# A change to a kernel

A Trainium2 kernel in raw Bass. Each change is traced through the code before it is run; then its result is given, and at the end why.

## The inputs

From the reference program:

~~~python
D_MODEL = 1024
BATCH = 1
SEQ = 512
DEPTH = 1
HEAD_DIM = 64
DIFF_HEADS = 4
DIFF_V_DIM = 2 * HEAD_DIM
DSA_HEADS = 4
DSA_LATENT = 128
DSA_V_DIM = 64
IDX_HEADS = 8
IDX_DIM = 32
DSA_TOPK_MAX = 256
MOBA_HEADS = 4
MOBA_BLOCK = 256
MOBA_TOPK_MAX = 3
N_BUCKETS = 32
MAX_DISTANCE = 128
N_BIAS_HEADS = DIFF_HEADS + DSA_HEADS + MOBA_HEADS
D_FF = 4 * D_MODEL
Q_BLOCK = 128
MOBA_Q_CHUNK = 32
EPS = 1e-6
A_Q = DIFF_HEADS * 2 * HEAD_DIM
A_K = DIFF_HEADS * 2 * HEAD_DIM
A_V = DIFF_HEADS * DIFF_V_DIM
B_Q = DSA_HEADS * DSA_LATENT
B_KV = DSA_LATENT
B_IQ = IDX_HEADS * IDX_DIM
B_IK = IDX_DIM
B_IW = IDX_HEADS
C_QKV = MOBA_HEADS * HEAD_DIM
G_COLS = 3 * D_MODEL
SPLIT_SIZES = (A_Q, A_K, A_V, B_Q, B_KV, B_IQ, B_IK, B_IW, C_QKV, C_QKV, C_QKV, G_COLS)
IN_COLS = A_Q + A_K + A_V + B_Q + B_KV + B_IQ + B_IK + B_IW + 3 * C_QKV + G_COLS
DEPTH_2 = 2
DEEPNORM_ALPHA = (2 * DEPTH_2) ** 0.25
DEEPNORM_BETA = (8 * DEPTH_2) ** -0.25
LN_EPS = 1e-5
CONV_CH = D_MODEL
def setup_inputs(seed=0):
    out = dict(first_inputs(seed))
    for name, value in second_inputs(seed + 1).items():
        if name != "x":
            out[name + "_2"] = value
    return out
def setup_inputs(seed=0):
    import zlib
    import numpy as np
    out = dict(_drawn_inputs(seed))
    spreads = {}
    factors = {'norm_mix': 4.771,
     'gate_b': 8.0,
     'diff_subln': 7.499,
     'dsa_kv_norm': 8.0,
     'norm_mlp': 3.163,
     'even_conv_b_2': 8.0,
     'even_conv_ln_g_2': 8.0,
     'even_conv_ln_b_2': 8.0,
     'even_ssm_conv_b_2': 8.0,
     'even_d_skip_2': 8.0,
     'even_ssm_norm_g_2': 8.0,
     'odd_head_norm_g_2': 8.0}
    for name, (base, spread) in spreads.items():
        noise = np.random.default_rng([zlib.crc32(name.encode()), seed]).standard_normal(out[name].shape)
        drawn = base * np.exp(spread * noise) if base else spread * noise
        out[name] = __import__('jax').numpy.asarray(drawn.astype(out[name].dtype))
    for name, factor in factors.items():
        out[name] = (out[name] * factor).astype(out[name].dtype)
    return out
~~~

## The kernel

This version passes the check below. Parts that the changes do not touch are left out, as marked.

~~~python
import math
from contextlib import ExitStack
import numpy as np
import concourse.bass as bass
from concourse import mybir
F32 = mybir.dt.float32
F32R = mybir.dt.float32r
ALU = mybir.AluOpType
ACT = mybir.ActivationFunctionType
AX = mybir.AxisListType
P = 128
D = 1024
S = 512
KC = D // P
# ... lines 15 to 19 left out
IDX_HEADS = 8
IDX_DIM = 32
# ... lines 22 to 36 left out
CONV_W = 31
# ... lines 38 to 40 left out
XBC_C = XBC // P
EV_VAL, EV_GATE, EV_Z, EV_XBC, EV_DT = 0, D, 2 * D, 3 * D, 3 * D + XBC
# ... lines 43 to 57 left out
ADA_LATE = 40
# ... lines 59 to 64 stand in the diff
    half = BUCKETS // 2
# ... lines 66 to 84 left out
class Progress:
    def __init__(self, sem, name, known):
        self.sem, self.name, self.known = sem, name, known
        self.count, self.marks = 0, {}
    def up(self, *mark, by=1):
        self.count += by
        if mark:
            self.marks[mark] = self.count
        return by
    def at(self, *mark):
# ... lines 95 to 98 left out
    def wait_ge(self, progress, *mark):
        value = mark[0] if isinstance(mark[0], int) else progress.at(*mark)
        if value > self.seen.get(progress.name, 0):
            self.seen[progress.name] = value
            self.e.wait_ge(progress.sem, value)
class Ring:
    def __init__(self, name, bufs, rings, after=None):
        self.bufs, self.after, self.known = bufs, after, rings.known and rings.known[name]
        self.place, self.freed, self.n = {}, {}, 0
        self.holds, self.out, self.before = [None] * len(bufs), set(), {}
        self.progress = rings.progress
# ... lines 110 to 115 left out
        name, count = self.known["freed"][self.holds[i]]
# ... lines 117 to 123 left out
        name, count = self.known["freed"][key]
        return self.progress[name], count
    def hold(self, i, *key):
        progress, count = self.until(i)
        self.before[key] = progress.name, count
        self.holds[i], self.place[key] = key, i
        self.out.add(i)
    def held(self, *key):
        if self.known is None:
            return self.progress["pe"], 1
        name, count = self.known["before"][key]
        return self.progress[name], count
    def back(self, i):
        self.out.discard(i)
    def take(self, *key):
        while self.n % len(self.bufs) in self.out:
            self.n += 1
        i = self.n % len(self.bufs)
        self.n += 1
        freed = self.until(i)
        self.holds[i], self.place[key] = key, i
        return self.bufs[i], freed
    def of(self, *key):
        return self.bufs[0 if self.known is None else self.known["place"][key]]
    def free(self, progress, *key):
        self.freed[key] = progress.name, progress.count
# ... lines 150 to 153 left out
        self.progress, self.known, self.made = progress, known, {}
# ... lines 155 to 158 left out
        self.split, self.first, self.final, self.pair, self.apart = split, first, final, pair, apart
# ... lines 160 to 172 left out
def plan(A):
# ... lines 174 to 176 left out
    plans = {"ada first": ada[:16]}
# ... lines 178 to 212 left out
        plans[stage] = units[:-TAIL]
# ... lines 214 to 233 left out
    def memory(li):
        m = ("mem", li)
        return iter([Step(("memory", li), k) for k in range(0, KC, 2)]
                    + columns_of(("mv", li), A["xa_w_v_2"][li], 0, D, m, MEM)
                    + columns_of(("mk", li), A["xa_w_k_2"][li], 0, D, m, MEM))
    zs, kv = iter(columns_of("z", even, EV_Z, D, "X3")), memory(0)
    for st in STEPS:
        plans["scan", st] = [next(zs)] if st % 2 else []
    yout = iter(columns_of("yout", e_out[D:2 * D, :], 0, D, "y2", lead=True))
    plans["y lead"] = [next(yout) for _ in range(3)]
    plans["gated"] = [next(kv) for _ in range(2)]
# ... lines 245 to 253 stand in the diff
        plans[stage, "out first"] = units[:LEAD]
        plans[stage, "out"] = []
        for u in units[LEAD:]:
            plans[stage, "out"].append(u)
            if u.m >= len(units) // 2:
                plans[stage, "out"].append(next(kv))
        for k in range(KC):
            plans[stage, "norm", k] = [next(kv)]
        plans[stage, "kv"] = list(kv)
# ... lines 263 to 315 left out
def program(nc, A, out, schedule):
    ctx = ExitStack()
    with ctx:
        def sb(name, shape, dtype=F32):
            return ctx.enter_context(nc.sbuf_tensor(name, shape, dtype))
# ... lines 321 to 334 left out
        plans, units, unit_of = plan(A)
# ... lines 336 to 355 left out
        sq = sb("sq", [P, 2, S])
# ... lines 357 to 368 left out
        banks = [ctx.enter_context(nc.psum_tensor(f"ps{i}", [P, 512], F32)) for i in range(8)]
# ... lines 370 to 384 left out
        lin = Ring("lin", banks[0:4], rings)
# ... lines 386 to 388 left out
        att4 = Ring("att4", banks[4:8], rings)
        sq_rings = {}
        before = None
        EVEN_SQ = ("conv", "g0", "g1")
        for st in ("mix", "n0", "r0", "r1", "conv", "g0", "g1") + tuple((i, j) for i in (1, 2) for j in range(3)):
            if st not in EVEN_SQ[1:]:
                before = Ring(f"sq {st}", [sq[:, 0, :], sq[:, 1, :]], rings, after=before)
# ... lines 396 to 399 left out
        packs, _ = area(o1, 6, P)
# ... lines 401 to 409 left out
        for n, names in enumerate(pack_lists):
            at = 0
# ... lines 412 to 420 left out
        def columns(name, m, k):
            n, at, _ = col[name]
            return vec[:, n, at + m:at + m + k]
        def column(name, m=0):
            return columns(name, m, 1)
        def conv_tap(t, m):
            r = t * KC + m
            return vec[:, 3 + r // P, r % P:r % P + 1]
# ... lines 429 to 438 left out
        kv, o = area(o, NT, P)
# ... lines 440 to 447 left out
        bias, o = area(o, 12, S)
# ... lines 449 to 488 left out
        VALW = S + CONV_W - 1
        XW_ = S + SSM_CONV - 1
        o = 0
        val, o = area(o, KC, VALW)
        conv = val[:, :, 0:S]
        O_Z = o
        zT, o = area(o, KC, S)
        O_XBC = o
        xbc, o = area(o, XBC_C, S)
# ... lines 498 to 509 left out
        conv_q, o = area(o, S)
# ... lines 511 to 534 left out
        gv, o = area(o, NT, D)
# ... lines 536 to 551 left out
        ot, _ = area(0, NT, D)
# ... lines 553 to 558 left out
        stage_of = lambda u: RESIDUAL.get(u.name) or DEEPNORM[u.name]
        BLOCK_NORMS = tuple(DEEPNORM.values())
# ... lines 561 to 563 left out
            return lin, u.out, HALVES[half]
        BEFORE = {(1, 1): (1, 0), (1, 2): (1, 1), (2, 0): (1, 2), (2, 1): (2, 0), (2, 2): (2, 1)}
# ... lines 566 to 572 stand in the diff
        def splits_of():
            to, done = {}, -1
            for u in units:
                ahead = sum(v.split for v in units[u.n + 1:done + 1])
                while done < min(u.n + RAW_SLOTS - 1, len(units) - 1) and (done < u.n or ahead < SPLIT_AHEAD):
                    done += 1
                    ahead += done > u.n and units[done].split
                to[u.n] = done
            for name, us in plans.items():
                if name[-1] == "lead":
                    for u, v in zip(units[us[0].n - TAIL:us[0].n], us):
                        to[u.n] = v.n
                    to[us[0].n] = us[-1].n + 1
# ... lines 586 to 608 stand in the diff
                    return XH[:, k, :], XL[:, k, :]
# ... lines 610 to 620 left out
        def sync_program(e):
# ... lines 622 to 624 left out
            for name, _ in pack_lists[0]:
                n, at, rows = col[name]
                e.dma_start(packs[at:at + rows, n, :], pack_rows(name)).then_inc(d_pack[n].sem, d_pack[n].up("all", by=16))
            e.dma_start(lamb[0:BUCKETS, 0:12], A["rel_bias"]).then_inc(d_table.sem, d_table.up("table", by=16))
            e.dma_start(onehot, A["c_onehot"]).then_inc(d_onehot.sem, d_onehot.up("onehot", by=16))
            for u in units:
                if u.raw == RAW_SLOTS:
                    w.wait_ge(pe, "unit", u.room.n)
                if u.raw_before:
                    old = u.raw_before
                    if old.name == "ada" and of_ada(old) == "dve":
                        w.wait_ge(dve, "ada sum", old.m)
# ... lines 637 to 651 left out
        def tensor_program(e):
# ... lines 653 to 699 left out
            def lead_products(us, half, sums=None, sums_at=4):
                hs = HALVES[half]
                outs = [(lin.of(*u.out) if half else bank_of(u))[:, hs] for u in us]
                for k in range(KC):
                    for u, b in zip(us, outs):
                        hi, lo = chunks(high_flat(u), u.kc, u.cols), chunks(flat(u, 1), u.kc, u.cols)
                        xh, _ = chunk_of(u, k)
# ... lines 707 to 713 left out
                for u, b in zip(us, outs):
                    hi = chunks(high_flat(u), u.kc, u.cols)
                    for k in range(KC):
                        _, xl = chunk_of(u, k)
# ... lines 718 to 795 left out
            def run(stage):
                run_units(plans[stage])
            def run_units(steps):
                steps = list(steps)
                while steps:
                    u = steps.pop(0)
                    if isinstance(u, Step):
                        memory_turn(u.name[1], u.m)
                    elif u.name == "ada" and of_ada(u) == "pe":
                        ada_column(u, late_bank[0][:, u.m:u.m + 1])
                    elif u.name == "ada":
                        if u.m > 16:
                            ada_total(u.m - 1)
                    elif u.apart:
                        for half in range(2):
                            tail_products(u, half)
                    else:
                        group = [u, steps.pop(0)] if u.pair else [u]
                        products(group)
                        for v in group:
                            if v.name in TURNED:
                                flush()
                                turning.append(v)
# ... lines 819 to 942 left out
            def block_out(h):
                if h % 2 == 0:
                    _, freed = att_out.take("o", "c", h // 2)
# ... lines 946 to 1116 left out
            run("gated")
# ... lines 1118 to 1124 stand in the diff
            w.wait_ge(*freed)
            w.wait_ge(pool, "sums", "conv", KC - 2)
            e.matmul(m_sum[:, :], ones[:, :], acc_s, start=True, stop=False)
            w.wait_ge(pool, "sumq", "conv", KC - 2)
            e.matmul(q_sum[:, :], ones[:, :], conv_q, start=True, stop=False)
            w.wait_ge(act, "conv out", KC - 1)
            e.matmul(m_sum[:, :], ones[:, :], conv[:, KC - 1, :], start=False, stop=True).then_inc(pe.sem, pe.up("m", "conv"))
            w.wait_ge(act, "sq", "conv", KC - 1)
# ... lines 1133 to 1138 stand in the diff
            lin.back(3)
# ... lines 1140 to 1281 left out
        def scalar_program(e):
# ... lines 1283 to 1286 left out
            def copy(o, i, *mark, scale=1.0):
                return e.activation(o, i, ACT.Copy, scale=scale).then_inc(act.sem, act.up(*mark))
            def round_ahead(n):
                while rounded[0] <= split_to[n]:
                    u = units[rounded[0]]
                    rounded[0] += 1
                    if u.split:
                        w.wait_ge(d_raw[u.raw], "unit", u.n)
                        if u.room:
                            w.wait_ge(pe, "unit", u.room.n)
                        if u.high_before:
                            w.wait_ge(pe, "unit", u.high_before.n)
                        e.activation(high_flat(u), flat(u, 0), ACT.Copy).then_inc(act.sem, act.up("high", u.n))
            def flush():
                while turned:
# ... lines 1302 to 1306 left out
                    if u.name == "iw":
                        copy(iw, b[:, 0:32].rearrange("p (a b) -> p a b", a=NT), "iw",
                             scale=IDX_HEADS ** -0.5 * IDX_DIM ** -0.5)
# ... lines 1310 to 1328 left out
                    e.activation(acc_q, src, ACT.Square).then_inc(act.sem, act.up("sq", st, 0))
# ... lines 1330 to 1332 left out
                    e.activation(s, src, ACT.Square).then_inc(act.sem, act.up("sq", st, i))
# ... lines 1334 to 1346 left out
                e.activation(s[:, hs], hT[:, u.m, hs], ACT.Square).then_inc(act.sem, act.up("sq", st, u.m, half))
# ... lines 1348 to 1397 left out
            def evacuate(u):
# ... lines 1399 to 1418 left out
                elif name == "gate":
# ... lines 1420 to 1423 left out
                    e.activation(g, b, ACT.Tanh, bias=gbh[:, m:m + 1], scale=0.5).then_inc(act.sem, act.up("tanh", m))
# ... lines 1425 to 1436 left out
                elif name == "evg":
# ... lines 1438 to 1440 left out
                    e.activation(g, b, ACT.Tanh, scale=0.5).then_inc(act.sem, act.up("evg", m))
                    lin.free(act, *u.out)
                elif name == "xbc":
# ... lines 1444 to 1446 left out
                    w.wait_ge(pool, "scan zero")
# ... lines 1448 to 1454 stand in the diff
                    w.wait_ge(*freed)
                    w.wait_ge(pe, "unit", u.n)
                    e.activation(s, b, ACT.Tanh, scale=0.5).then_inc(act.sem, act.up("z tanh", m))
                elif name == "og":
# ... lines 1459 to 1463 left out
                    e.activation(sca[:, m % 2, :], b, ACT.Tanh, scale=0.5).then_inc(act.sem, act.up("og tanh", m))
            def xbc_half(m):
                b = lin.of("xbc", m)
                w.wait_ge(dve, "short conv", m)
                e.activation(xbc[:, m, :], b[:, :], ACT.Identity, bias=hb12[:, m:m + 1], scale=0.5).then_inc(
                    act.sem, act.up("xbc half", m))
                s, freed = sil.take("xbc", m)
                w.wait_ge(*freed)
                e.activation(s, b[:, :], ACT.Tanh, bias=hb12[:, m:m + 1], scale=0.5).then_inc(
                    act.sem, act.up("xbc tanh", m))
                lin.free(act, "xbc", m)
# ... lines 1475 to 1483 left out
            def run_steps(steps):
                steps = list(steps)
                while steps:
                    u = steps.pop(0)
                    if isinstance(u, Step):
                        if u.name != "ada end":
                            memory_part(u.name[1], u.m)
                        continue
                    round_ahead(u.n)
                    evacuate(u)
                    if u.pair:
                        evacuate(steps.pop(0))
            def run(stage):
                run_steps(plans[stage])
            e.dma_start(const[:, :], A["c_square"]).then_inc(d_const.sem, d_const.up("const", by=16))
            w.wait_ge(pool, "packs zero")
            for n in (1, 2):
                for name, _ in pack_lists[n]:
                    _, at, rows = col[name]
# ... lines 1503 to 1638 left out
            def modulated_high(k, half):
                hs = HALVES[half]
                w.wait_ge(dve, "scaled", 1, k, half)
                e.activation(XH[:, k, hs], mlp_in[:, k, hs], ACT.Identity, bias=shift(1, k), scale=1.0).then_inc(
                    act.sem, high_done("X2", k, half))
            half_norm("r0", plans["w_o", "tail"], plans[(0, "ff1"), "lead"], modulated_high)
            def mlp(st, biases=lambda n: None):
# ... lines 1646 to 1656 left out
                for u in plans[st, "ff2"]:
                    run_steps([u])
# ... lines 1659 to 1664 left out
            half_norm("r1", plans[(0, "ff2"), "tail"], plans["ev", "lead"], final_high)
# ... lines 1666 to 1691 stand in the diff
                e.activation(e_, e_, ACT.Exp).then_inc(act.sem, act.up("exp", key))
# ... lines 1693 to 1709 stand in the diff
                w.wait_ge(pe, "seg", st)
# ... lines 1711 to 1713 left out
                        w.wait_ge(dve, "de", st - 2)
# ... lines 1715 to 1720 stand in the diff
                    hd = st * 4 + j
                    e.activation(DEC[:, j, :], DEC[:, j, :], ACT.Exp, bias=nacs[:, hd:hd + 1]).then_inc(
                        act.sem, act.up("dec", st))
            def scan_groups(c, g):
# ... lines 1725 to 1729 left out
                copy(CB[:, g, :], b[:, P:2 * P], "cb", c, g)
                copy(BM[:, g, :], b[:, 0:P], "bm", c, g)
                lin.free(act, "bc", c, g)
            def group_square(g, j):
                w.wait_ge(dve, "yz", g * 4 + j)
                if j == 0:
                    e.activation(acc_q, xbc[:, g * 4, :], ACT.Square).then_inc(act.sem, act.up("sq", f"g{g}", 0))
                else:
                    s, freed = gate_ring.take("square", g, j)
                    w.wait_ge(*freed)
                    e.activation(s, xbc[:, g * 4 + j, :], ACT.Square).then_inc(act.sem, act.up("sq", f"g{g}", j))
            def group_high(m):
# ... lines 1742 to 1753 stand in the diff
                    scan_decay(st + 1)
                if st == STEPS[-2]:
# ... lines 1756 to 1758 left out
                elif c < NT - 1 and q4 == 2:
                    scan_groups(c + 1, 0)
                if st == STEPS[-1]:
# ... lines 1762 to 1768 stand in the diff
            group_high(0)
# ... lines 1770 to 1776 left out
            round_ahead(plans["y lead"][0].n)
# ... lines 1778 to 1781 left out
            run_steps(out_items[:2])
# ... lines 1783 to 1792 stand in the diff
            def conv_silu(k):
                w.wait_ge(dve, "norm", "conv", k)
                e.activation(conv[:, k, :], conv[:, k, :], ACT.Identity, bias=column("even_conv_ln_b_2", k)).then_inc(
# ... lines 1796 to 1799 left out
                e.activation(s, conv[:, k, :], ACT.Tanh, scale=0.5).then_inc(act.sem, act.up("u tanh", k))
            def conv_high(k):
                w.wait_ge(dve, "u", k)
                w.wait_ge(pe, *unit_mark("z", KC - 1))
                e.activation(XH[:, k, :], conv[:, k, :], ACT.Copy, scale=0.5).then_inc(act.sem, act.up("xh", "X4", k))
# ... lines 1805 to 1815 left out
            def layer_high(st):
                def high(k, half):
                    hs = HALVES[half]
                    w.wait_ge(dve, "norm", st, k, half)
                    e.activation(XH[:, k, hs], hT[:, k, hs], ACT.Identity, bias=ln_b(st, k), scale=1.0).then_inc(
# ... lines 1821 to 1834 left out
            def cross_attention(stage):
# ... lines 1836 to 1845 left out
                def cross_end(hd, qt):
                    if qt == 0:
                        _, freed = pt_ring[li].take(hd)
# ... lines 1849 to 1986 left out
        def vector_program(e):
# ... lines 1988 to 2009 left out
                    e.tensor_tensor(acc, acc, sq_rings[st].of(st, i), ALU.add).then_inc(dve.sem, dve.up("sumq", st, i))
# ... lines 2011 to 2040 left out
                    dve.sem, dve.up("sumq", st, u.m, half))
# ... lines 2042 to 2098 left out
            def low_done(x, k, half):
                dve.up("xl", x, k, half)
                if half:
                    dve.marks["xl", x, k] = dve.count
# ... lines 2103 to 2109 stand in the diff
                    w.wait_ge(dve, tapped[m])
                e.scalar_tensor_tensor(out=o, in0=val[:, m, t:t + S], scalar=conv_tap(t, m), in1=o,
                                       op0=ALU.mult, op1=ALU.add).then_inc(dve.sem, dve.up("conv", m))
                tapped[m] = dve.count
            def xbc_end(m):
                w.wait_ge(act, "xbc tanh", m)
                e.scalar_tensor_tensor(out=xbc[:, m, :], in0=sil.of("xbc", m), scalar=1.0, in1=xbc[:, m, :],
                                       op0=ALU.add, op1=ALU.mult).then_inc(dve.sem, dve.up("xbc", m))
                sil.free(dve, "xbc", m)
            def evacuate(u):
# ... lines 2120 to 2138 left out
                                           op0=ALU.mult, op1=ALU.add).then_inc(dve.sem, dve.up("yout", m))
# ... lines 2140 to 2148 left out
                elif name == "evv":
                    w.wait_ge(pe, "unit", u.n)
                    w.wait_ge(act, "evg", m)
                    w.wait_ge(pool, "scan zero")
                    e.scalar_tensor_tensor(out=val[:, m, CONV_W - 1:], in0=gate_ring.of("evg", m), scalar=1.0, in1=b[:, :],
                                           op0=ALU.add, op1=ALU.mult).then_inc(dve.sem, dve.up("val", m))
                    gate_ring.free(dve, "evg", m)
                    lin.free(dve, *u.out)
                elif name == "xbc":
                    tap = lambda j: column("even_ssm_conv_w_2", j * XBC_C + m)
                    r, more = raw_ring.of(m), list(slot_taps.get(("xbc", m), ()))
                    w.wait_ge(act, "short first", m)
                    last = None
                    for j in range(SSM_CONV - 1):
# ... lines 2163 to 2166 left out
                        e.scalar_tensor_tensor(out=b[:, :], in0=r[:, j:j + S], scalar=tap(j), in1=b[:, :],
# ... lines 2168 to 2174 stand in the diff
                    w.wait_ge(act, "z tanh", m)
                    e.scalar_tensor_tensor(out=zT[:, m, :], in0=s, scalar=1.0, in1=b[:, :], op0=ALU.add, op1=ALU.mult).then_inc(
# ... lines 2177 to 2179 left out
                elif name == "og":
# ... lines 2181 to 2184 left out
            def ada_sum(u):
# ... lines 2186 to 2192 left out
                for k in range(2, KC):
                    w.wait_ge(dve, dve.count - 1)
                    e.scalar_tensor_tensor(out=a[:, k % 2, :], in0=wt[:, k, :], scalar=cond[:, k, :], in1=a[:, k % 2, :],
                                           op0=ALU.mult, op1=ALU.add).then_inc(dve.sem, dve.up("ada sum", u.m))
            def ada_total(m):
                b = att_now[0].of("ada", m)
                w.wait_ge(pe, "ada", m)
                e.tensor_tensor(modc[:, m:m + 1], b[:, 0:1], column("ada_b", m), ALU.add).then_inc(dve.sem, dve.up("mod", m))
# ... lines 2201 to 2215 left out
            def run_steps(steps):
                steps = list(steps)
                while steps:
                    u = steps.pop(0)
                    if isinstance(u, Step):
                        memory_part(u.name[1], u.m)
                        continue
                    lower_ahead(u.n)
                    if u.name == "ada" and of_ada(u) == "pe":
                        continue
                    if u.name == "ada":
                        if u.m > 16:
                            ada_total(u.m - 1)
                        ada_sum(u)
                    else:
                        evacuate(u)
                        if u.pair:
                            evacuate(steps.pop(0))
            def run(stage):
                run_steps(plans[stage])
# ... lines 2236 to 2271 left out
            def scaled(k):
                o, freed = sq_rings["n0"].take(k)
                w.wait_ge(*freed)
                w.wait_ge(act, "rstd", "mix")
                w.wait_ge(dve, "gain", 0)
                e.scalar_tensor_tensor(out=o, in0=hT[:, k, :], scalar=gain(0, k), in1=stat[:, 0, :],
                                       op0=ALU.mult, op1=ALU.mult).then_inc(dve.sem, dve.up("scaled", 0, k))
# ... lines 2279 to 2401 left out
                        e.tensor_tensor(acc, acc, causal[:, S - (qt + 1) * P:S], ALU.add).then_inc(dve.sem, dve.up("index", qt))
# ... lines 2403 to 2465 left out
                                       op0=ALU.mult, op1=ALU.mult).then_inc(dve.sem, dve.up("scaled", 1, k, half))
# ... lines 2467 to 2506 left out
            def conv_taps(*slot):
                for m, t in slot_taps[slot]:
                    long_tap(m, t)
# ... lines 2510 to 2549 left out
            conv_taps("gv", "lead")
# ... lines 2551 to 2558 left out
                    conv_taps("gv", i)
# ... lines 2560 to 2563 left out
                    conv_taps("gv", i)
            def scan_mask(st):
                E1, DEC, _ = (sets[st % 2][:, j, :, :] for j in range(3))
# ... lines 2567 to 2576 left out
            def scan_decay(st):
                c, q4 = divmod(st, 4)
                DEC = sets[st % 2][:, 1, :, :]
# ... lines 2580 to 2628 left out
            def group_square(g, j):
                w.wait_ge(act, "sq", f"g{g}", j)
                if j > 1:
                    w.wait_ge(dve, "sumq", f"g{g}", j - 1)
                e.tensor_tensor(acc_q, acc_q, gate_ring.of("square", g, j), ALU.add).then_inc(
                    dve.sem, dve.up("sumq", f"g{g}", j))
                gate_ring.free(dve, "square", g, j)
            def group_norm(m):
                w.wait_ge(act, "rstd", f"g{m // 4}")
                e.scalar_tensor_tensor(out=xbc[:, m, :], in0=xbc[:, m, :], scalar=column("even_ssm_norm_g_2", m),
                                       in1=stat[:, 2, :], op0=ALU.mult, op1=ALU.mult).then_inc(dve.sem, dve.up("y2", m))
            def group_low(m):
                low_part(y_low[:, m, :], xbc[:, m, :], y_high[:, m, :], "y2", m)
# ... lines 2642 to 2649 stand in the diff
                if st + 1 in STEPS:
                    scan_mask(st + 1)
                    for m, t in slot_taps["scan", st][:2]:
                        long_tap(m, t)
                    scan_decay(st + 1)
                if st == STEPS[-2]:
# ... lines 2656 to 2723 left out
                        dve.sem, dve.up("norm", st, k))
# ... lines 2725 to 2747 left out
            def block_norm(st, tail, lead):
# ... lines 2749 to 2753 left out
                def norm(k, half):
# ... lines 2755 to 2758 left out
                                           op0=ALU.mult, op1=ALU.mult).then_inc(dve.sem, dve.up("norm", st, k, half))
# ... lines 2760 to 2959 left out
        def gpsimd_program(e):
# ... lines 2961 to 2971 left out
            def add_input(st, i, src, *mark):
                if i:
                    w.wait_ge(act if st == "conv" else dve, *mark, i)
                    if i > 1:
                        w.wait_ge(pool, pool.count)
                    elif st in BEFORE:
                        w.wait_ge(dve, "norm", BEFORE[st], KC - 1)
                    else:
                        w.wait_ge(act, "sq", st, 0)
                    e.tensor_tensor(acc_s, src(0) if i == 1 else acc_s, src(i), ALU.add).then_inc(pool.sem, pool.up("sums", st, i))
# ... lines 2982 to 2986 left out
                    pool.sem, pool.up("sums", st, u.m, half))
# ... lines 2988 to 3012 left out
            def run_steps(steps):
                steps = list(steps)
                while steps:
                    u = steps.pop(0)
                    if isinstance(u, Step):
                        continue
                    lower_ahead(u.n)
                    evacuate(u)
                    if u.pair:
                        evacuate(steps.pop(0))
            def run(stage):
                run_steps(plans[stage])
# ... lines 3025 to 3067 left out
            e.memset(val[:, :, 0:CONV_W - 1], 0.0).then_inc(pool.sem, pool.up())
            e.memset(raw[:, :, 0:SSM_CONV - 1], 0.0).then_inc(pool.sem, pool.up())
# ... lines 3070 to 3088 stand in the diff
                E1, _, CE = (sets[st % 2][:, j, :, :] for j in range(3))
                w.wait_ge(act, "e1", st)
# ... lines 3091 to 3095 left out
            def scan_inputs(c, g):
# ... lines 3097 to 3101 left out
                for par in range(2):
                    e.tensor_tensor(pair(XW)[:, g * 4:g * 4 + 4, par, :],
                                    pair(XP)[:, g * 4:g * 4 + 4, par, par * DH:(par + 1) * DH],
                                    dtec[:, g * 4:g * 4 + 4, par].unsqueeze(2).to_broadcast([P, 4, DH]), ALU.mult).then_inc(
# ... lines 3106 to 3116 stand in the diff
                    scan_decay(st + 1)
                if c < NT - 1 and q4 == 0:
                    scan_inputs(c, 1)
                elif c < NT - 2 and q4 == 2:
                    scan_inputs(c + 1, 0)
                run(("scan", st))
                conv_inputs("scan", st)
            def load_memory(li):
                e.dma_start(mem, A["mem_2"][0].rearrange("(t p) n -> p t n", p=P)).then_inc(d_mem[li].sem, d_mem[li].up("mem", by=16))
            w.wait_ge(pe, "y", STEPS[-1])
# ... lines 3127 to 3132 left out
            conv_inputs("conv wait")
# ... lines 3134 to 3178 left out
        with nc.Block() as block:
            @block.sync
            def _(e):
                sync_program(e)
            @block.scalar
            def _(e):
                scalar_program(e)
            @block.vector
            def _(e):
                vector_program(e)
            @block.gpsimd
            def _(e):
                gpsimd_program(e)
            @block.tensor
            def _(e):
# ... lines 3194 to 3202 left out
def kernel(**inputs):
# ... lines 3204 to 3210 left out
        A = {key[3:]: nc.dram_tensor(key, a.shape, mybir.dt.from_np(a.dtype), kind="ExternalInput").ap()
             for key, a in arrays.items()}
# ... lines 3213 to 3215 left out
    nc, _ = described(described(None)[1])
    r = run_bass_kernel_spmd(nc, [arrays], core_ids=[0])
    return r.results[0]["out"]
~~~

## The check

Each version is built for the chip and then run in the instruction-level simulator with its race detector on. The run must end, and the outputs must be finite and agree with the reference within bounds. A version can fail by a data race, a semaphore race, a deadlock, NaN or inf, wrong values, a read of memory that it has not written, or a refusal by the build. The simulator fills memory that was never written with NaN and refuses most reads of bytes that still belong to an earlier tile.

## Change 1, to the kernel above

~~~diff
--- before.py
+++ after.py
@@ -59,6 +59,7 @@
 STEPS = range(16)
 XBC_ORDER = (0, 1, 2, 3, 8, 10, 4, 5, 6, 7, 9, 11)
 XBC_FIRST = 10
+POOL_GROUP = 1
 def t5_bucket(n):
     n = np.maximum(n, 0)
     nf = np.maximum(n, 1).astype(np.float32)
@@ -245,9 +246,9 @@
     plans["y out"] = []
     for n, u in enumerate(yout):
         plans["y out"] += [u] + [next(kv) for _ in range(2 if n < 1 else 1)]
-    plans["conv wait"] = [next(kv) for _ in range(3)]
+    plans["conv wait"] = [next(kv) for _ in range(2)]
     for k in range(KC):
-        plans["conv norm", k] = [next(kv) for _ in range(1 if k else 2)]
+        plans["conv norm", k] = [next(kv) for _ in range(2 if k < 2 else 1)]
     assert not next(kv, None)
     before_norm((1, "out"), columns_of(("out", 1), e_out[0:D, :], 0, D, "X4", lead=True))
     def mixer_out(stage, units, kv):
@@ -566,7 +567,8 @@
         NORMED = {(1, 0): "X5", (1, 1): "X6", (1, 2): "X7", (2, 0): "X9", (2, 1): "X10"}
         acc_s, acc_q = stat[:, 0, :], stat[:, 1, :]
         squares_of = lambda st: conv_q if st == "conv" else acc_q
-        conv_bank = [banks[3], banks[7]]
+        conv_at = [banks[3 if j % 2 == 0 else 7] for j in range(KC)]
+        conv_at[POOL_GROUP:] = [zT[:, KC - 1, :]] + conv_at[POOL_GROUP:-1]
         mean, msq, rstd = (stat[:, j, :] for j in range(3))
         def unit_mark(name, m):
             return "unit", unit_of[name, m].n
@@ -586,23 +588,28 @@
                     to[us[1].n], to[us[2].n] = us[-1].n + 2, us[-1].n + 2
             return to
         split_to = splits_of()
-        taps = [(0, t) for t in range(1, CONV_W)]
-        for m in range(1, KC):
-            ahead = 6 if m % 2 else 28
-            at = (m - 1) * (CONV_W - 1) + ahead
-            taps[at:] = [v for t in range(1, CONV_W) for v in ([(m - 1, t + ahead)] if t + ahead < CONV_W else []) + [(m, t)]]
-        tap_slots = {("gv", "lead"): 6} | {("gv", i): 8 for i in range(14)} | {("xbc", m): 3 for m in XBC_ORDER[:8]}
-        tap_slots |= {("scan", st): 3 for st in STEPS}
+        groups = [m for m in range(KC) if m != POOL_GROUP]
+        taps = [(groups[0], t) for t in range(1, CONV_W)]
+        for j in range(1, len(groups)):
+            ahead = 6 if j % 2 else 28
+            at = (j - 1) * (CONV_W - 1) + ahead
+            taps[at:] = [v for t in range(1, CONV_W)
+                         for v in ([(groups[j - 1], t + ahead)] if t + ahead < CONV_W else []) + [(groups[j], t)]]
+        tap_slots = {("gv", "lead"): 6} | {("gv", i): 7 for i in range(14)} | {("xbc", m): 3 for m in XBC_ORDER[:XBC_FIRST]}
+        tap_slots |= {("xbc end",): 6}
+        tap_slots |= {("scan", st): 2 for st in STEPS}
         out_items = plans["y lead"] + plans["y out"]
-        tap_slots |= {("y out", i): 0 if isinstance(u, Step) else 3 if u.name != "yout" else 2 if i < 3 else 5
+        tap_slots |= {("y out", i): 0 if isinstance(u, Step) else 2 if i == 4 or u.name != "yout" else 1 if i < 3 else 4
                       for i, u in enumerate(out_items)}
-        tap_slots["conv wait",] = (CONV_W - 1) * KC - sum(tap_slots.values())
+        tap_slots["conv wait",] = (CONV_W - 1) * len(groups) - sum(tap_slots.values())
         slot_taps, conv_ends, taps_done = {}, {}, 0
         for slot, n in tap_slots.items():
             slot_taps[slot] = taps[taps_done:taps_done + n]
             conv_ends[slot] = [m for m, t in slot_taps[slot] if t == CONV_W - 1]
             taps_done += n
-        assert sorted(v for ts in slot_taps.values() for v in ts) == [(m, t) for m in range(KC) for t in range(1, CONV_W)]
+        assert sorted(v for ts in slot_taps.values() for v in ts) == [(m, t) for m in groups for t in range(1, CONV_W)]
+        pool_taps = {("gv", i): 2 for i in range(1, 14)} | {("xbc", m): 1 for m in XBC_ORDER[:4]}
+        assert sum(pool_taps.values()) == CONV_W - 1
         def chunk_of(u, k):
             if isinstance(u.x, str):
                 if u.x[0] == "X":
@@ -1118,7 +1125,7 @@
             products(lead[:2], 1)
             products(lead[2:], 1)
             run("y out")
-            run("conv wait")
+            run_units(plans["conv wait"][:1])
             m_sum, freed = att4.take("m", "conv")
             w.wait_ge(*freed)
             q_sum, freed = att4.take("q", "conv")
@@ -1133,6 +1140,7 @@
             e.matmul(q_sum[:, :], ones[:, :], sq_rings["conv"].of("conv", KC - 1), start=False, stop=True).then_inc(
                 pe.sem, pe.up("q", "conv"))
             sq_rings["conv"].free(pe, "conv", KC - 1)
+            run_units(plans["conv wait"][1:])
             for k in range(KC):
                 run(("conv norm", k))
             flush()
@@ -1448,7 +1456,7 @@
                     copy(r[:, SSM_CONV - 1:], b, "raw", m)
                     w.wait_ge(act, "raw", m)
                     copy(b, b, "short first", m, scale=column("even_ssm_conv_w_2", (SSM_CONV - 1) * XBC_C + m))
-                    if m:
+                    if 0 < XBC_ORDER.index(m) < XBC_FIRST:
                         xbc_half(XBC_ORDER[XBC_ORDER.index(m) - 1])
                 elif name == "z":
                     s, freed = sil.take("z", m)
@@ -1666,26 +1674,30 @@
             w.wait_ge(d_prm, "all")
             e.activation(prm[:, 1, :], prm[:, 1, :], ACT.Exp).then_inc(act.sem, act.up("a"))
             def conv_first(m):
-                if m < 2:
-                    w.wait_ge(*(lin, att4)[m].held("conv"))
-                else:
-                    w.wait_ge(act, "sq", "conv", m - 2)
+                if m in groups[:2]:
+                    w.wait_ge(*(lin, att4)[groups.index(m)].held("conv"))
+                elif m != POOL_GROUP:
+                    w.wait_ge(act, "sq", "conv", groups[groups.index(m) - 2])
                 w.wait_ge(dve, "val", m)
                 w.wait_ge(dve, "half taps")
-                copy(conv_bank[m % 2][:, :], val[:, m, 0:S], "first", m, scale=conv_tap(0, m))
-            def conv_out(*slot):
+                copy(conv_at[m][:, :], val[:, m, 0:S], "first", m, scale=conv_tap(0, m))
+            def conv_end(m, progress):
+                w.wait_ge(progress, "conv", m)
+                e.activation(conv[:, m, :], conv_at[m][:, :], ACT.Identity, bias=column("even_conv_b_2", m)).then_inc(
+                    act.sem, act.up("conv out", m))
+                s = conv_q
+                if m:
+                    s, freed = sq_rings["conv"].take("conv", m)
+                    w.wait_ge(*freed)
+                e.activation(s, conv_at[m][:, :], ACT.Square, bias=column("even_conv_b_2", m)).then_inc(
+                    act.sem, act.up("sq", "conv", m))
+                if m in groups[:-2]:
+                    conv_first(groups[groups.index(m) + 2])
+            def conv_out(*slot, before=None):
                 for m in conv_ends[slot]:
-                    w.wait_ge(dve, "conv", m)
-                    e.activation(conv[:, m, :], conv_bank[m % 2][:, :], ACT.Identity, bias=column("even_conv_b_2", m)).then_inc(
-                        act.sem, act.up("conv out", m))
-                    s = conv_q
-                    if m:
-                        s, freed = sq_rings["conv"].take("conv", m)
-                        w.wait_ge(*freed)
-                    e.activation(s, conv_bank[m % 2][:, :], ACT.Square, bias=column("even_conv_b_2", m)).then_inc(
-                        act.sem, act.up("sq", "conv", m))
-                    if m + 2 < KC:
-                        conv_first(m + 2)
+                    if before:
+                        round_ahead(before.n)
+                    conv_end(m, dve)
             run(("ev", "lead"))
             def log1p_exp_minus(x, e_, u_, ln, key):
                 w.wait_ge(dve, "minus abs", key)
@@ -1693,17 +1705,20 @@
                 w.wait_ge(dve, "one plus", key)
                 e.activation(ln, u_, ACT.Ln).then_inc(act.sem, act.up("ln", key))
             conv_first(0)
+            nexts = dict(zip(plans["ev gv"] + plans["ev xbc"], plans["ev gv"][1:] + plans["ev xbc"] + plans["ev xbc end"]))
             for i, u in enumerate(plans["ev gv"]):
                 run_steps([u])
                 if i == 0:
-                    conv_first(1)
+                    conv_first(POOL_GROUP)
+                if u.name == "evv" and u.m == groups[1]:
+                    conv_first(groups[1])
                 if i == 3:
                     flush()
                     log1p_exp_minus(dt_, sc1, sc2, sc3, "dt")
                 if i == 6:
                     w.wait_ge(dve, "dte")
                     e.activation(dte, dte, ACT.Exp).then_inc(act.sem, act.up("dte"))
-                conv_out("gv", i)
+                conv_out("gv", i, before=nexts[u])
             def scan_decay(st):
                 E1, DEC, CE = (sets[st % 2][:, j, :, :] for j in range(3))
                 bb = att4.of("seg", st)[:, :].rearrange("p (a b) -> p a b", a=4)
@@ -1715,6 +1730,8 @@
                 elif st == 1:
                     w.wait_ge(dve, "xbc", XBC_ORDER[-1])
                 e.activation(E1, bb, ACT.Exp).then_inc(act.sem, act.up("e1", st))
+                if st == 0:
+                    xbc_half(XBC_ORDER[XBC_FIRST - 1])
                 w.wait_ge(dve, "seg", st)
                 w.wait_ge(dve, "nacs")
                 for j in range(4):
@@ -1742,12 +1759,17 @@
                 high_part(y_high[:, m, :], xbc[:, m, :], "y2", m, (dve, "y2", m))
             for u in plans["ev xbc"]:
                 run_steps([u])
-                if ("xbc", u.m) in conv_ends:
-                    conv_out("xbc", u.m)
+                conv_out("xbc", u.m, before=nexts[u])
+                if u.m == XBC_ORDER[7]:
+                    conv_end(POOL_GROUP, pool)
             scan_groups(0, 0)
             scan_decay(0)
-            run("ev xbc end")
-            xbc_half(XBC_ORDER[-1])
+            zs = {st: plans["scan", st | 1][0] for st in STEPS}
+            for u in plans["ev xbc end"]:
+                run_steps([u])
+                xbc_half(u.m)
+                if u.m == XBC_ORDER[XBC_FIRST]:
+                    conv_out("xbc end", before=plans["ev xbc end"][1])
             for st in STEPS:
                 c, q4 = divmod(st, 4)
                 if st + 1 in STEPS:
@@ -1762,7 +1784,7 @@
                     round_ahead(plans["scan", st][0].n)
                     rms("g0", 4 * P, 1, stat[:, 2, :])
                 run(("scan", st))
-                conv_out("scan", st)
+                conv_out("scan", st, before=zs.get(st))
                 if st == STEPS[-3]:
                     for j in range(3):
                         group_square(0, j)
@@ -1783,10 +1805,9 @@
             for i in range(2, len(out_items)):
                 run_steps(out_items[i:i + 1])
                 for n in (0, 1, 2) if i == 2 else (i,):
-                    conv_out("y out", n)
-            run_steps(plans["conv wait"][:2])
-            conv_out("conv wait")
-            run_steps(plans["conv wait"][2:])
+                    conv_out("y out", n, before=plans["conv wait"][0] if i == len(out_items) - 1 else None)
+            conv_out("conv wait", before=plans["conv wait"][0])
+            run("conv wait")
             lin.free(act, "conv")
             att4.free(act, "conv")
             layer_rstd("conv")
@@ -2103,7 +2124,7 @@
                 return 1
             tapped = {}
             def long_tap(m, t):
-                o = conv_bank[m % 2][:, :]
+                o = conv_at[m][:, :]
                 if t == 1:
                     w.wait_ge(act, "first", m)
                 else:
@@ -2168,7 +2189,7 @@
                                                op0=ALU.mult, op1=ALU.add).then_inc(dve.sem, dve.up("short conv", m))
                         last = dve.count
                     raw_ring.free(dve, m)
-                    if m:
+                    if 0 < XBC_ORDER.index(m) < XBC_FIRST:
                         xbc_end(XBC_ORDER[XBC_ORDER.index(m) - 1])
                 elif name == "z":
                     s = sil.of("z", m)
@@ -2642,8 +2663,12 @@
             run("ev xbc")
             scan_inputs(0, 0)
             scan_mask(0)
+            xbc_end(XBC_ORDER[XBC_FIRST - 1])
             scan_decay(0)
-            run("ev xbc end")
+            run_steps(plans["ev xbc end"][:1])
+            conv_taps("xbc end")
+            xbc_end(XBC_ORDER[XBC_FIRST])
+            run_steps(plans["ev xbc end"][1:])
             xbc_end(XBC_ORDER[-1])
             for st in STEPS:
                 c, q4 = divmod(st, 4)
@@ -3070,19 +3095,35 @@
             e.memset(XP, 0.0).then_inc(pool.sem, pool.up())
             e.memset(ST, 0.0).then_inc(pool.sem, pool.up("scan zero"))
             run(("ev", "lead"))
+            added = []
+            def conv_input(m):
+                if m and m < KC - 1:
+                    w.wait_ge(act, "conv out", m)
+                    w.wait_ge(*((pool, "sums", "conv", added[-1]) if added[1:] else (act, "sq", "conv", 0)))
+                    e.tensor_tensor(acc_s, acc_s if added[1:] else conv[:, 0, :], conv[:, m, :], ALU.add).then_inc(
+                        pool.sem, pool.up("sums", "conv", m))
+                    w.wait_ge(act, "sq", "conv", m)
+                    if added[1:]:
+                        w.wait_ge(pool, "sumq", "conv", added[-1])
+                    e.tensor_tensor(conv_q, conv_q, sq_rings["conv"].of("conv", m), ALU.add).then_inc(
+                        pool.sem, pool.up("sumq", "conv", m))
+                    sq_rings["conv"].free(pool, "conv", m)
+                added.append(m)
             def conv_inputs(*slot):
                 for m in conv_ends[slot]:
-                    if m < KC - 1:
-                        add_input("conv", m, lambda k: conv[:, k, :], "conv out")
-                    if 0 < m < KC - 1:
-                        w.wait_ge(act, "sq", "conv", m)
-                        if m > 1:
-                            w.wait_ge(pool, "sumq", "conv", m - 1)
-                        e.tensor_tensor(conv_q, conv_q, sq_rings["conv"].of("conv", m), ALU.add).then_inc(
-                            pool.sem, pool.up("sumq", "conv", m))
-                        sq_rings["conv"].free(pool, "conv", m)
+                    conv_input(m)
+            tap_of = iter(range(1, CONV_W))
+            def own_taps(*slot):
+                o, m = conv_at[POOL_GROUP], POOL_GROUP
+                for t in [next(tap_of) for _ in range(pool_taps.get(slot, 0))]:
+                    w.wait_ge(*((act, "first", m) if t == 1 else (pool, "conv", m, t - 1)))
+                    e.scalar_tensor_tensor(out=o, in0=val[:, m, t:t + S], scalar=conv_tap(t, m), in1=o,
+                                           op0=ALU.mult, op1=ALU.add).then_inc(pool.sem, pool.up("conv", m, t))
+                    if t == CONV_W - 1:
+                        pool.marks["conv", m] = pool.count
             for i, u in enumerate(plans["ev gv"]):
                 run_steps([u])
+                own_taps("gv", i)
                 conv_inputs("gv", i)
             def scan_decay(st):
                 c, q4 = divmod(st, 4)
@@ -3106,11 +3147,15 @@
                         pool.sem, pool.up("xw", c, g))
             for u in plans["ev xbc"]:
                 run_steps([u])
-                if ("xbc", u.m) in conv_ends:
-                    conv_inputs("xbc", u.m)
+                own_taps("xbc", u.m)
+                conv_inputs("xbc", u.m)
+                if u.m == XBC_ORDER[7]:
+                    conv_input(POOL_GROUP)
             scan_decay(0)
             scan_inputs(0, 0)
-            run("ev xbc end")
+            run_steps(plans["ev xbc end"][:1])
+            conv_inputs("xbc end")
+            run_steps(plans["ev xbc end"][1:])
             for st in STEPS:
                 c, q4 = divmod(st, 4)
                 if st + 1 in STEPS:
~~~

### Trace

1. The diff, hunk by hunk.
 - `POOL_GROUP = 1` is new.
 - Plans: "conv wait" drops from 3 to 2 items, and "conv norm" 1 rises from 1 to 2.
 - `conv_at` replaces `conv_bank`. Group 1 now accumulates in SBUF `zT[:, KC - 1, :]`, the others in banks 3 and 7.
 - `groups`, `taps` and `tap_slots` are rebuilt without group 1, and `pool_taps` is added.
 - PE: one "conv wait" item runs before the conv sums, the rest after.
 - ACT: `xbc_half` is guarded by index. `conv_first`, `conv_end`, `conv_out(before=)`, `nexts` and `zs` are new or changed. `xbc_half(7)` moves inside `scan_decay(0)`.
 - DVE: `long_tap` uses `conv_at`, `xbc_end` moves, and a slot "xbc end" is added.
 - Pool: `conv_input`, `own_taps` and the new call places.

2. Plan counts. `memory` yields 4 Steps + 8 mv + 8 mk = 20. Takes before: 2 (gated) + 6 (y out) + 3 + 9 = 20. Takes after: 2 + 6 + 2 + (2+2+6) = 20. `assert not next(kv, None)` holds.

3. `conv_at` by hand. The initial list is 3,7,3,7,3,7,3,7. `conv_at[1:] = [zT] + conv_at[1:-1]` gives group 0→3, 1→zT, 2→7, 3→3, 4→7, 5→3, 6→7, 7→3. With `groups` = [0,2,3,4,5,6,7], two groups two places apart share a bank, and `w.wait_ge(act, "sq", "conv", groups[groups.index(m) - 2])` names exactly the previous owner. Bank reuse is guarded.

4. Tap order by hand. It starts with (0,1)..(0,30). For j = 1, group 2, `ahead` is 6 and `at` is 6, so `taps[6:]` becomes (0,7),(2,1),(0,8),(2,2),... with (0,30) at index 52. For j = 2, `at` is 58: (2,29)@58, (3,1)@59, (2,30)@60. Later ends: (3,30)@112, (4,30)@120, (5,30)@172, (6,30)@180, (7,30)@209. The total is 210, as the sorted assert needs.

5. Slots: lead takes 0..5, gv i takes 6+7i..12+7i, xbc takes 104..133, "xbc end" 134..139, scan 140..171. The y out items (3 lead + 11) sum to 3+4+0+0+4+2+4+2+4+2+4+2 = 31, leaving 7 for "conv wait". No count is negative, and `sum(pool_taps.values())` is 26 + 4 = 30. The asserts hold.

6. Does each tap slot come after what its taps need? Slot ("gv", 0) holds indices 6..12: (0,7),(2,1),(0,8),(2,2),(0,9),(2,3),(0,10). So DVE meets (2,1) in its first gv slot. `long_tap(2, 1)` does `if t == 1: w.wait_ge(act, "first", m)`, a wait for "first", 2.

7. Who raises "first", 2? Only `conv_first(2)` on ACT. It is called in the gv loop after `run_steps([u])` under `if u.name == "evv" and u.m == groups[1]`, that is, after the evv unit of column 2. It also contains `w.wait_ge(dve, "val", m)` with m = 2 before the copy. "val", 2 is raised by DVE's own `evacuate` of evv 2: `dve.up("val", m)`.

8. Is evv 2 evacuated by DVE at or before gv item 0? The leads and ev units total 8 evg + 8 evv plus the dt unit, 17; fourteen gv slots leave three for the lead. ACT calls `conv_first(0)` right after the lead, and `conv_first(1)` at i == 0 served the former (1,1)@7 in slot gv 0. A natural reading is lead = evg 0, evv 0, evg 1 and item 0 = evv 1. Then evv 2 comes around item 2 or later.
 For evv 2 to be item 0, the lead would have to hold evg 0, evv 0, evg 1, evv 1 and evg 2, five units. Three are what `to[us[1].n], to[us[2].n]` and the three-wide y lead suggest. The plan line for "ev" and the DVE gv loop head are left out, so the exact item order rests on this reading.

9. Following it on DVE: `conv_taps("gv", "lead")` does (0,1)..(0,6); item 0 is evacuated, raising "val", 1; then slot gv 0 does (0,7) and stops at the wait for act "first", 2. DVE is one in-order stream, so evv 2 is never reached.
 On ACT: `conv_first(1)` passes with "val", 1; item 1 (evg 2) passes; at evv 2 `conv_first(2)` waits for dve "val", 2. Neither moves. Before the change the second interleaved group was 1, whose val was item 0, so this cycle is new. It does not depend on timing.

10. Remaining places. Pool taps: own tap 1 waits act "first", 1; later ones wait on ("conv", 1, t-1), so the in-place chain is ordered. `val[:, 1, ...]` is reached through the same "first" wait, which follows dve "val", 1, and the halved taps follow "half taps". `pool.marks["conv", m] = pool.count` supplies the mark that `conv_end(POOL_GROUP, pool)` waits on. All operands are SBUF, so the PSUM ban on GpSimd in the Trainium skill's PSUM page is kept. Whether the builder accepts `scalar_tensor_tensor` on Pool, the Trainium skill does not say.

11. zT chunk 7: z 7 is written at step 15 by DVE after act "z tanh", 7, which follows `conv_end(1)` on ACT. That closes the late side. What shared those bytes earlier sits in left-out lines.

12. `conv_input`: end order is 0,2,3,4, then 1 after `XBC_ORDER[7]` (120 falls in xbc slot 5), then 5,6,7. Group 6 is last among the added ones, so PE's `w.wait_ge(pool, "sums", "conv", KC - 2)` still covers all. `sq_rings["conv"]` is taken on ACT in the same order.

13. xbc tail: `xbc_half(7)` in ACT's `scan_decay(0)` needs dve "short conv", 7, finished in `run("ev xbc")`; DVE's `xbc_end(7)` stands after `scan_mask(0)` and before DVE's `scan_decay(0)`. `xbc_half(9)` and `xbc_half(11)` follow their units, matched by `xbc_end`. No cycle appears there.

14. Weighing. The cycle of steps 6 to 9 is met early and on every schedule: DVE waits on "first", 2, ACT waits on "val", 2, and DVE would produce that only later in its own stream. The older zT bytes and the Pool operation are merely possible faults. The forecast is a deadlock; the remaining doubt is the hidden unit order and DVE loop.

Verdict before the run: it deadlocks (chance of passing: 14 in 100).

### Result

The version was refused by the build.

~~~text
ValueError: I-5599: Engine Pool is invalid for TensorScalarPtr instruction. Must be DVE. A scalar_tensor_tensor runs only on the Vector engine (DVE), and the compiler refuses the program. Use nc.vector.scalar_tensor_tensor
  line 3234, in program: @block.gpsimd
  line 3236, in _: gpsimd_program(e)
  line 3126, in gpsimd_program: own_taps("gv", i)
  line 3120, in own_taps: e.scalar_tensor_tensor(out=o, in0=val[:, m, t:t + S], scalar=conv_tap(t, m), in1=o,
~~~

## Trying a fix

The message names `e.scalar_tensor_tensor` at line 3120, reached from `own_taps("gv", i)` at line 3126: Pool may not run this TensorScalarPtr form, only DVE may. The change set it off by giving group 1 to Pool with DVE's instruction. Step 10 left that open. A repair can keep the taps on Pool with instructions it already runs: `tensor_tensor` with a broadcast operand, as `scan_inputs` uses. The product needs scratch; `zT[:, KC - 2, :]` is next written at step 13.

The cycle of steps 6 to 9 would remain. At least 16 gate and value units over 14 slots leave at most three in the lead, so evv 2 is no earlier than item 2, yet (2,1) stands in slot gv 0. It must move later; evv 2 is likely item 2 or 3.

~~~diff
--- before.py
+++ after.py
@@ -592,9 +592,10 @@
         taps = [(groups[0], t) for t in range(1, CONV_W)]
         for j in range(1, len(groups)):
-            ahead = 6 if j % 2 else 28
+            ahead = 17 if j == 1 else 6 if j % 2 else 28
             at = (j - 1) * (CONV_W - 1) + ahead
             taps[at:] = [v for t in range(1, CONV_W)
                          for v in ([(groups[j - 1], t + ahead)] if t + ahead < CONV_W else []) + [(groups[j], t)]]
-        tap_slots = {("gv", "lead"): 6} | {("gv", i): 7 for i in range(14)} | {("xbc", m): 3 for m in XBC_ORDER[:XBC_FIRST]}
+        tap_slots = {("gv", "lead"): 6} | {("gv", i): 3 if i < 4 else 9 if i < 10 else 8 for i in range(14)}
+        tap_slots |= {("xbc", m): 3 for m in XBC_ORDER[:XBC_FIRST]}
         tap_slots |= {("xbc end",): 6}
         tap_slots |= {("scan", st): 2 for st in STEPS}
@@ -3115,9 +3116,11 @@
             tap_of = iter(range(1, CONV_W))
             def own_taps(*slot):
-                o, m = conv_at[POOL_GROUP], POOL_GROUP
+                o, m, part = conv_at[POOL_GROUP], POOL_GROUP, zT[:, KC - 2, :]
                 for t in [next(tap_of) for _ in range(pool_taps.get(slot, 0))]:
                     w.wait_ge(*((act, "first", m) if t == 1 else (pool, "conv", m, t - 1)))
-                    e.scalar_tensor_tensor(out=o, in0=val[:, m, t:t + S], scalar=conv_tap(t, m), in1=o,
-                                           op0=ALU.mult, op1=ALU.add).then_inc(pool.sem, pool.up("conv", m, t))
+                    e.tensor_tensor(part, val[:, m, t:t + S], conv_tap(t, m).to_broadcast([P, S]), ALU.mult).then_inc(
+                        pool.sem, pool.up("tap", m, t))
+                    w.wait_ge(pool, "tap", m, t)
+                    e.tensor_tensor(o, o, part, ALU.add).then_inc(pool.sem, pool.up("conv", m, t))
                     if t == CONV_W - 1:
                         pool.marks["conv", m] = pool.count
~~~

Both new Pool instructions are of a kind it already issues, and each waits for the one before. With `ahead` 17, (2,1) is index 18, the first of slot gv 4. Group 0 ends at 41 in gv 6, group 2 at 60 in gv 8, and (4,1) is 67 in gv 9. The gv total stays 98, so later slots keep their taps. The risks are a hidden user of the scratch bytes, the unseen unit order, and later waits not yet reached. Chance of passing: 62 in 100.

The patched version was refused by the build.

~~~text
IndexError: pop from empty list
  line 3236, in _: vector_program(e)
  line 2576, in vector_program: step_widths(list(slot_taps["gv", i]))
  line 2556, in step_widths: fill(1)
  line 2536, in fill: long_tap(*taps.pop(0))
~~~

### A second try, on top of the first

The first try's patch fell short: its new slot sizes brought this refusal. Pool is built after DVE, so the new Pool instructions were not reached. In DVE's program `step_widths(list(slot_taps["gv", i]))` hands one slot's taps to `fill`, which pops them one at a time, and the list ran out. Change 1's 7 per slot had built this program through; the first try cut slots gv 0 to 3 to 3 and left every other one at 8 or more. So the call is at one of those four, likely item 3, where ACT computes the same step widths, or item 2.

The repair must give those slots 7 again and still keep (2,1) out of them. Taking the saving from gv 0 and gv 1 does both: 6 + 1 + 1 + 7 + 7 = 22 taps come first, all of group 0.

~~~diff
--- before.py
+++ after.py
@@ -592,9 +592,9 @@
         taps = [(groups[0], t) for t in range(1, CONV_W)]
         for j in range(1, len(groups)):
-            ahead = 17 if j == 1 else 6 if j % 2 else 28
+            ahead = 21 if j == 1 else 6 if j % 2 else 28
             at = (j - 1) * (CONV_W - 1) + ahead
             taps[at:] = [v for t in range(1, CONV_W)
                          for v in ([(groups[j - 1], t + ahead)] if t + ahead < CONV_W else []) + [(groups[j], t)]]
-        tap_slots = {("gv", "lead"): 6} | {("gv", i): 3 if i < 4 else 9 if i < 10 else 8 for i in range(14)}
+        tap_slots = {("gv", "lead"): 6} | {("gv", i): 1 if i < 2 else 7 if i < 4 else 9 if i < 6 else 8 for i in range(14)}
         tap_slots |= {("xbc", m): 3 for m in XBC_ORDER[:XBC_FIRST]}
         tap_slots |= {("xbc end",): 6}
~~~

Slots gv 2 and gv 3 have 7 taps, enough for `fill` as in change 1. (2,1) is index 22, the first of gv 4. Group 0 ends at 37 in gv 5, as before the change; (2,30) is 60 in gv 8 and (4,1) 67 in gv 9. The gv sum stays 98. Doubts are a `step_widths` call at item 0 or 1, the scratch bytes in `zT`, and the Pool taps, which no run has reached yet. Chance of passing: 60 in 100.

The patched version passed the check.

The pass confirms the Pool split and the slot counts together, though not on a chip; no run tested the later place of (2,1) alone. It cures the refusal, keeps group 1 on Pool, and moves six DVE taps out of each of gv 0 and 1 into later gv slots. "At least 16" gives a lead of two or more; "at most three" needs at most 17 units. "must give those slots 7": two got 1. Item order and the place of the `step_widths` call were guesses about left-out lines, where any earlier users of the `zT` bytes also lie.

## Why change 1 failed

The build's own message decides the case: the fused `scalar_tensor_tensor` belongs to DVE, wherever its operands lie. All of them are in SBUF here, so the PSUM ban of step 10 is not what was broken. Before the change taps 1 to 30 of every column went through `long_tap` on DVE, while tap 0 was ScalarE's copy in `conv_first`.

On a chip. The build refuses this version, so no program exists and nothing reaches a chip.

The trace in hindsight. Step 10 reached the fatal line but left the instruction's engine open, and step 14 ranked it "merely possible". A refusal comes while the program is being emitted, before any wait runs, so it outranks a deadlock. The verdict foresaw a failure but named another fault.

The printed code gave a hint: before the change every printed `scalar_tensor_tensor` stands in `vector_program`, while the printed Pool compute is `tensor_tensor` and `memset`. That hint is no proof, but it deserved more weight.

The cycle of steps 6 to 9 was never run. Slot ("gv", 0) does hold (2,1), and "first", 2 does come only from `conv_first(2)` after evv 2, so it is likely a second fault, resting on the item order that step 8 read. The patched version puts (2,1) in slot gv 4, so its pass neither confirms nor refutes that cycle. The counts of steps 2 to 5 hold.

To carry over. When a change moves an operation to another engine, settle first whether that engine accepts that instruction at all. An instruction that the printed kernel issues only on DVE, newly emitted on Pool, is a build question that precedes any analysis of waits.
